# A change to a kernel

A Trainium2 kernel in raw Bass. Each change is traced through the code before it is run; then its result is given, and at the end why.

## The inputs

From the reference program:

~~~python
D_MODEL = 1024
BATCH = 1
SEQ = 256
DEPTH = 1
DEC_BATCH = 1
DEC_SEQ = 1024
PAST_LEN = 128
SSD_D_INNER = 1024
SSD_HEAD_DIM = 64
SSD_N_HEADS = SSD_D_INNER // SSD_HEAD_DIM
SSD_N_GROUPS = 2
SSD_D_STATE = 64
SSD_CONV = 5
SSD_CHUNK = 128
SSD_CONV_DIM = SSD_D_INNER + 2 * SSD_N_GROUPS * SSD_D_STATE
ATTN_HEADS = 8
ATTN_HEAD_DIM = 64
ATTN_V_DIM = 2 * ATTN_HEAD_DIM
ATTN_QK_WIDTH = ATTN_HEADS * 2 * ATTN_HEAD_DIM
ATTN_V_WIDTH = ATTN_HEADS * ATTN_V_DIM
Q_BLOCK = 128
REL_BUCKETS = 32
REL_MAX_DIST = 128
PEER_N_KEYS = 128
PEER_N_EXPERTS = PEER_N_KEYS * PEER_N_KEYS
PEER_HEADS = 8
PEER_D_KEY = 128
PEER_TOPK = 16
PEER_TOKEN_BLOCK = 128
IN_WIDTH = SSD_D_INNER + SSD_CONV_DIM + 2 * SSD_N_HEADS + 2 * ATTN_QK_WIDTH + ATTN_V_WIDTH + 2 * D_MODEL
EPS = 1e-6
kernel_name = "hybrid_ssd_diffattn_peer_encoder"
~~~

The reference program's inputs, by name, type and shape:

~~~text
x_prompt: float32 [1, 256, 1024]
x_sample: float32 [1, 1024, 1024]
rel_bias: float32 [32, 8]
norm1_gain: float32 [1, 1024]
w_in: float32 [1, 1024, 7456]
conv_w: float32 [1, 5, 1, 1280]
conv_b: float32 [1, 1280]
dt_bias_f: float32 [1, 16]
dt_bias_b: float32 [1, 16]
a_log_f: float32 [1, 16]
a_log_b: float32 [1, 16]
d_skip: float32 [1, 16]
ssd_norm_gain: float32 [1, 1024]
w_ssd_proj: float32 [1, 1024, 1024]
q_norm_gain: float32 [1, 64]
k_norm_gain: float32 [1, 64]
lambda_q1: float32 [1, 64]
lambda_k1: float32 [1, 64]
lambda_q2: float32 [1, 64]
lambda_k2: float32 [1, 64]
subln_gain: float32 [1, 128]
w_attn_proj: float32 [1, 1024, 1024]
w_out: float32 [1, 1024, 1024]
norm2_gain: float32 [1, 1024]
peer_w_q: float32 [1, 1024, 1024]
peer_sub_keys: float32 [1, 2, 128, 64]
peer_u: float32 [1, 16384, 1024]
peer_v: float32 [1, 16384, 1024]
~~~

## The kernel

This version passes the check below. Parts that the changes do not touch are left out, as marked.

~~~python
import math
from contextlib import ExitStack
import concourse.bass as bass
from concourse import mybir
F32 = mybir.dt.float32
U32 = mybir.dt.uint32
ALU = mybir.AluOpType
ACT = mybir.ActivationFunctionType
AX = mybir.AxisListType
P = 128
D = 1024
DC = D // P
PROMPT, SAMPLE = 256, 1024
T = PROMPT + SAMPLE
TB = T // P
SEQS = ((0, PROMPT), (PROMPT, SAMPLE))
SPANS = ((0, 512), (512, 512), (1024, 256))
EPS = 1e-6
SSD_HEADS, SSD_HD, STATE = 16, 64, 64
HEADS, HD = 8, 64
CONV = 5
CONV_TILES = 10
ROW_Z, ROW_XBC, ROW_Q, ROW_K, ROW_GS, ROW_GA = 0, 1024, 2304, 3328, 4352, 5376
PROJ_TILES = 50
# ... lines 25 to 32 left out
    def __init__(self, eng, sem, base=0):
        self.eng, self.sem, self.n = eng, sem, base
# ... lines 35 to 54 left out
def constants(nc, ctx):
    c = Consts(nc)
    c.ident = ctx.enter_context(nc.sbuf_tensor("ident", [P, P], F32))
    c.ones = ctx.enter_context(nc.sbuf_tensor("ones", [P, P], F32))
    c.exchange = ctx.enter_context(nc.sbuf_tensor("exchange", [P, P], F32))
    filled = ctx.enter_context(nc.semaphore("c_filled"))
    shaped = ctx.enter_context(nc.semaphore("c_shaped"))
    with nc.Block() as block:
        @block.gpsimd
        def _(pool):
            pool.memset(c.ones[:], 1.0).then_inc(filled, 1)
            pool.wait_ge(filled, 1)
            pool.affine_select(out=c.ident[:], in_=c.ones[:], compare_op=ALU.is_equal, fill=0.0, base=0,
                               pattern=[[-1, P]], channel_multiplier=1).then_inc(shaped, 1)
            pool.affine_select(out=c.exchange[:], in_=c.ones[:], compare_op=ALU.is_equal, fill=0.0, base=1 - P,
                               pattern=[[1, P]], channel_multiplier=1).then_inc(shaped, 1)
            pool.wait_ge(shaped, 2)
    return c
def project(nc, c, x, gain1, w_feat, w_v, w_dt, feat, v_tok, dt_tok):
    with ExitStack() as ctx:
        sb = lambda n, s, d=F32: ctx.enter_context(nc.sbuf_tensor(n, s, d))
        sem = c.semaphore
        FR = mybir.dt.float32r
        PASSES = ((0, 0), (0, 1), (1, 0))
        x_in = [sb(f"x_in{b}", [P, D]) for b in range(2)]
# ... lines 80 to 91 left out
        turned = [ctx.enter_context(nc.psum_tensor(f"turned{b}", [P, 4, P], F32)) for b in range(2)]
# ... lines 93 to 96 left out
        ms_done, x_scaled, x_turned = sem("p_ms_done"), sem("p_x_scaled"), sem("p_x_turned")
# ... lines 98 to 104 left out
        stored = [c.software_semaphore(f"p_stored{b}") for b in range(2)]
# ... lines 106 to 111 left out
        with nc.Block() as block:
# ... lines 113 to 238 left out
            def _(pe):
                def tile_part(s, b, half):
                    t0, tn = SPANS[s]
                    if s == 0 and half == 0:
                        pe.wait_ge(w_lo, b + 1)
                    if b == 0 and half == 0:
                        for q in range(2):
                            pe.wait_ge(x_lo[q], (t0 + tn) // P)
# ... lines 247 to 253 left out
                for n in range(TB):
# ... lines 255 to 257 left out
                    for q in range(2):
# ... lines 259 to 262 left out
                        last.then_inc(x_turned, 1)
# ... lines 264 to 293 left out
            def _(pool):
                def part_lo(piece, b, hi, lo):
                    pool.wait_ge(w_hi, piece + 1)
                    nc.gpsimd.tensor_tensor(lo, raw[b][:], hi.bitcast(F32), ALU.subtract).then_inc(w_lo, 1)
                def x_part_lo(n):
                    at = (slice(None), slice(0, 4), slice(n * P, (n + 1) * P))
                    pool.wait_ge(x_hi, 2 * n + 1)
                    nc.gpsimd.tensor_tensor(xn[1][at], xt[0][:], xn[0][at].bitcast(F32), ALU.subtract).then_inc(x_lo[0], 1)
# ... lines 302 to 309 left out
                nc.gpsimd.tensor_tensor(wdt[1][:], wdt_raw[:], wdt[0][:].bitcast(F32), ALU.subtract).then_inc(dt_lo, 1)
                def store(n, b, i):
                    pool.wait_ge(evacuated[b], i + 1)
                    pool.dma_start(feat[bass.ds(n * P, P), :], out[b][:]).then_inc(stored[b], 16)
# ... lines 314 to 335 left out
def ssd(nc, c, feat, dt_tok, conv_w, conv_b, vec32, d_col, gain, yn_feat):
    QUADS, C4 = 4, 4 * SSD_HD
    EB = 4
    PADW = 2 * (CONV - 1) + T
    CONVW = PADW - (CONV - 1)
    CONV_AT = ((0, 0, PROMPT), (PROMPT + 4, PROMPT, SAMPLE))
    steps = []
    for t0, n in SEQS:
# ... lines 344 to 367 stand in the diff
        a = sb("a", [P, TB, 32])
        ncs = sb("ncs", [P, 2, TB, 16])
        wst = sb("wst", [P, 2, TB, 16])
        dec = sb("dec", [P, TB, 16])
        xpad = [sb(f"xpad{j}", [P, PADW]) for j in range(2)]
        cacc = [sb(f"cacc{j}", [P, CONVW]) for j in range(2)]
        bT, cT = sb("bT", [P, T]), sb("cT", [P, T])
        b_tok = sb("b_tok", [P, TB, P])
# ... lines 376 to 410 stand in the diff
        z_done, dve_q = sem("s_z_done"), sem("s_dve_q")
        sq_done, sum_done, root_done = sem("s_sq_done"), sem("s_sum_done"), sem("s_root_done")
        norm_done, out_stored, sem_recip = sem("s_norm_done"), sem("s_out_stored"), sem("s_recip_done")
        ncs_f = ncs.rearrange("p d c h -> p d (c h)")
        wst_f = wst.rearrange("p d c h -> p d (c h)")
        row_b = ROW_XBC + D
        with nc.Block() as block:
            @block.sync
            def _(sp):
# ... lines 420 to 423 left out
                sp.dma_start(v32[:], vec32.unsqueeze(0).broadcast_to([P, 2, 32])).then_inc(small_in, 16)
                with nc.allow_non_contiguous_dma(reason="32 step sizes of a token"):
                    sp.dma_start(dt[:], dt_tok.rearrange("(c p) n -> p c n", p=P)).then_inc(small_in, 16)
                sp.wait_ge(masks, 1)
                for j in range(2):
                    for at, t0, n in CONV_AT:
                        sp.dma_start(xpad[j][:, at + 2:at + 2 + n],
                                     feat[row_b + j * P:row_b + (j + 1) * P, t0:t0 + n]).then_inc(bc_in, 16)
                def load_x(q, j):
                    for at, t0, n in CONV_AT:
                        row = ROW_XBC + (2 * q + j) * P
                        sp.dma_start(xpad[j][:, at + 2:at + 2 + n], feat[row:row + P, t0:t0 + n]).then_inc(x_in, 16)
# ... lines 436 to 442 stand in the diff
                sp.wait_ge(act_a, 3)
                for g in range(2):
                    for half in range(2):
                        sp.dma_start(cdup[64 * half:64 * half + 64, g, :], cT[64 * g:64 * g + 64, :]).then_inc(dup_in, 16)
                for j in range(2):
# ... lines 448 to 461 stand in the diff
                sp.wait_ge(out_stored, 8 * 16)
            @block.gpsimd
            def _(pool):
                for j in range(2):
# ... lines 466 to 471 stand in the diff
                    out=out[:], in_=in_[:], compare_op=op, fill=fill, base=0, pattern=[[l, P]], channel_multiplier=k)
                sel(upto, c.ones, ALU.is_ge, 0.0, 1, -1)
# ... lines 474 to 489 stand in the diff
                    weigh(0, k)
                for n in range(LAST):
                    for qn, k in ahead(STEPS_AT, n):
                        if qn < QUADS:
                            weigh(qn, k)
            @block.scalar
            def _(act):
                act.wait_ge(small_in, 96)
                act.wait_ge(dve_a, 2)
                for j, dst in enumerate((bT, cT)):
# ... lines 500 to 502 left out
                    ins.then_inc(act_a, 1)
                act.wait_ge(dve_a, 3)
                nc.scalar.activation(tmp[1][:], tmp[0][:], ACT.Abs).then_inc(act_a, 1)
                act.wait_ge(act_a, 3)
                nc.scalar.activation(tmp[1][:], tmp[1][:], ACT.Exp, scale=-1.0).then_inc(act_a, 1)
                nc.scalar.activation(acol[:], v32[:, 1, :], ACT.Exp).then_inc(act_a, 1)
                act.wait_ge(dve_a, 4)
                nc.scalar.activation(tmp[3][:], tmp[2][:], ACT.Ln).then_inc(act_a, 1)
                act.wait_ge(dve_a, 5)
# ... lines 512 to 521 stand in the diff
                    nc.scalar.activation(cbT[:, k // TB, k % TB, :], py[k % 2][:, 0:P], ACT.Copy).then_inc(act_a, 1)
                def silu_x(q):
                    for j in range(2):
                        act.wait_ge(conv_done, 2 * q + j + 1)
                        for at, t0, n in CONV_AT:
                            ins = nc.scalar.activation(xT[q % 2][j][:, t0:t0 + n], cacc[j][:, at:at + n], ACT.Silu,
# ... lines 528 to 575 stand in the diff
                        act.wait_ge(sum_done, k - 1)
# ... lines 577 to 583 stand in the diff
                pe.wait_ge(act_a, 1)
                for ch in range(TB):
                    if ch >= 2:
# ... lines 587 to 626 stand in the diff
                    if q:
                        pe.wait_ge(scanned, q * NS + k)
                    elif k >= 2:
                        pe.wait_ge(scanned, k - 1)
                    bank = state_bank[1] if q else state_bank[0][k % 2]
                    for d, ch in enumerate(steps[k]):
                        last = nc.tensor.matmul(bank[64 * d:64 * d + 64, :], b_tok[:, ch, 64 * g:64 * g + 64], xw[k % 2][d][:],
                                                start=True, stop=True)
                    last.then_inc(states_done, 1)
                def outputs(n):
                    q, ch = divmod(n, TB)
                    if ch == 0:
                        pe.wait_ge(scanned, (q + 1) * NS)
                    pe.wait_ge(m_done, n + 1)
                    pe.wait_ge(ce_done, n + 1)
                    if n >= 2:
# ... lines 643 to 655 stand in the diff
                    states(0, k)
# ... lines 657 to 670 stand in the diff
                for k in range(8):
# ... lines 672 to 679 stand in the diff
            def _(dve):
                pa = Chain(dve, dve_a)
                dve.wait_ge(small_in, 96)
                dve.wait_ge(bc_in, 64)
# ... lines 684 to 696 left out
                def tap(q, i):
                    j, k = divmod(i, CONV)
                    if k == 0:
                        dve.wait_ge(x_in, (q + 1) * 64)
                        if q:
                            dve.wait_ge(silu_done, 2 * (q - 1) + j + 1)
                        else:
                            dve.wait_ge(act_a, j + 1)
# ... lines 705 to 715 left out
                nc.vector.tensor_tensor(tf[0], dt[:], v32[:, 0:1, :].broadcast_to([P, TB, 32]), ALU.add).then_inc(dve_a, 1)
                dve.wait_ge(act_a, 4)
                nc.vector.tensor_scalar(tf[2], tf[1], 1.0, None, ALU.add).then_inc(dve_a, 1)
                dve.wait_ge(act_a, 6)
# ... lines 720 to 722 left out
                dq.link(nc.vector.tensor_tensor(tf[2], tf[2], dt[:], ALU.add))
                dq.link(nc.vector.tensor_tensor(tf[3], tf[3], dt[:], ALU.add))
                dq.link(nc.vector.reciprocal(tf[2], tf[2]))
                dq.link(nc.vector.tensor_tensor(tf[3], tf[3], tf[2], ALU.mult))
                dq.link(nc.vector.tensor_tensor(tf[3], tf[3], tf[1], ALU.mult))
                dq.link(nc.vector.tensor_scalar(tf[0], tf[0], 0.0, None, ALU.max))
                dq.link(nc.vector.tensor_tensor(dt[:], tf[3], tf[0], ALU.add))
# ... lines 730 to 735 stand in the diff
                dve.wait_ge(pe_a, TB + 2)
# ... lines 737 to 743 stand in the diff
                dve.wait_ge(act_a, 8)
                for d in range(2):
                    ins = nc.vector.tensor_tensor(wst[:, d], wst[:, d], dt[:, :, 16 * d:16 * d + 16], ALU.mult)
# ... lines 747 to 765 stand in the diff
                        dve.wait_ge(scanned, q * NS + k)
                    for d, ch in enumerate(steps[k]):
                        r = slice(64 * d, 64 * d + 64)
                        ins = nc.vector.tensor_tensor(h4(scan_t[r, :]), h4(prev[q % 2][r, ch, :]),
                                                      dec[r, ch, 4 * q:4 * q + 4].unsqueeze(2).broadcast_to([64, 4, 64]), ALU.mult)
                    dq.step(ins)
                def advance(q, k):
                    dq.settle()
                    dve.wait_ge(states_done, q * NS + k + 1)
                    bank = state_bank[1] if q else state_bank[0][k % 2]
                    for d, ch in enumerate((steps[k][0] + 1, steps[k][1] - 1)):
                        r = slice(64 * d, 64 * d + 64)
                        ins = nc.vector.tensor_tensor(prev[q % 2][r, ch, :], scan_t[r, :], bank[r, :], ALU.add)
                    ins.then_inc(scanned, 1)
                def matrix(n):
                    q, ch = divmod(n, TB)
                    nc.vector.tensor_tensor(ecs[n % EB][:], ecs[n % EB][:],
# ... lines 783 to 789 stand in the diff
                def add_skip(n):
                    q, ch = divmod(n, TB)
                    dve.wait_ge(y_done, n + 1)
                    for j in range(2):
                        ins = nc.vector.scalar_tensor_tensor(
                            out=y_all[:, 2 * q + j, ch * P:(ch + 1) * P], in0=xT[q % 2][j][:, ch * P:(ch + 1) * P],
                            scalar=dcol[:, 2 * q + j:2 * q + j + 1], in1=py[n % 2][:, j * P:(j + 1) * P],
                            op0=ALU.mult, op1=ALU.add)
                    ins.then_inc(y_read, 1)
                def gate_quad(q):
# ... lines 800 to 819 stand in the diff
                    for qn, i in ahead(TAPS_AT, n):
                        if qn + 1 < QUADS:
                            tap(qn + 1, i)
                    for qn, k in scans[:1]:
                        advance(qn, k)
                    if 0 < n <= LAST:
# ... lines 826 to 830 left out
                    for qn, k in scans[1:]:
                        advance(qn, k)
                    if n % TB == 2 and n > TB:
                        gate_quad(n // TB - 1)
# ... lines 835 to 846 stand in the diff
                                                       in1=cacc[g][:, 0:T], op0=ALU.mult, op1=ALU.mult).then_inc(norm_done, 1)
def attention(nc, c, feat, v_tok, rel_bias, bucket_hot, q_gain, k_gain, lam_vecs, sub_gain, o_feat):
    LEFT = SAMPLE - P
    STRIP = LEFT + SAMPLE
    RT = 2 * SAMPLE
    blocks = []
    groups = []
    for t0, n in SEQS:
# ... lines 855 to 868 left out
    EB = 5
    LAG = 3
    POOLED = 640
    assert NB % EB == 0 and NG == 3
    with ExitStack() as ctx:
        sb = lambda n, s, d=F32: ctx.enter_context(nc.sbuf_tensor(n, s, d))
        ps = lambda n, s: ctx.enter_context(nc.psum_tensor(n, s, F32))
        sem = c.semaphore
# ... lines 877 to 881 left out
        ROWS = 32 * len(SPANS)
        half_one = sb("half_one", [P, 2 * ROWS - 2])
        col_one = sb("col_one", [P, 2 * ROWS - 1])
        FR = mybir.dt.float32r
# ... lines 886 to 912 left out
        sums = tr[0].rearrange("p a b -> p (a b)")[0:ROWS, :]
# ... lines 914 to 920 left out
        root_in, root_done, rinv_done = sem("a_root_in"), sem("a_root_done"), sem("a_rinv_done")
        rinv_hi, rinv_lo = sem("a_rinv_hi"), sem("a_rinv_lo")
        picked, spread, spread_read = sem("a_picked"), sem("a_spread"), sem("a_spread_read")
        sc_done = [sem(f"a_sc_done{m}") for m in range(2)]
        sc_read = [sem(f"a_sc_read{m}") for m in range(2)]
        nmx_done, exp_done, dve_q = sem("a_nmx_done"), sem("a_exp_done"), sem("a_dve_q")
# ... lines 927 to 933 left out
        with nc.Block() as block:
            @block.sync
            def _(sp):
                for dst, src in ((rel[:], rel_bias), (hot, bucket_hot), (qg[:], q_gain), (kg[:], k_gain), (sg_[:], sub_gain)):
                    sp.dma_start(dst, src).then_inc(small_in, 16)
                sp.dma_start(lamv[:], lam_vecs.unsqueeze(0).broadcast_to([P, 4, HD])).then_inc(small_in, 16)
                for j in range(4, 16):
                    sp.wait_ge(pre_sq, j - 3)
                    sp.dma_start(landing[j % 4], feat[ROW_Q + j * P:ROW_Q + (j + 1) * P, :]).then_inc(pre_in[j % 4], 16)
# ... lines 943 to 974 left out
            def _(pool):
# ... lines 976 to 986 left out
                for s in range(len(SPANS)):
                    pool.affine_select(out=by_half, in_=by_half, compare_op=ALU.not_equal, fill=1.0, base=-32 * s,
                                       pattern=[[-2, 16], [-1, 2], [0, 64]], channel_multiplier=1)
                    pool.affine_select(out=pick_o[:], in_=pick_o[:], compare_op=ALU.not_equal, fill=1.0, base=-32 * s,
                                       pattern=[[-1, HEADS], [0, P]], channel_multiplier=1).then_inc(pool_c, 1)
# ... lines 992 to 1011 left out
            def _(act):
# ... lines 1013 to 1036 left out
                def keep_output(g, h):
                    q0, qn = groups[g][0], groups[g][1]
# ... lines 1039 to 1047 left out
                def head(h, first=False):
# ... lines 1049 to 1088 left out
            def _(pe):
# ... lines 1090 to 1103 left out
                def spread_norms(h):
# ... lines 1105 to 1108 left out
                    for r in range(6):
                        t0, tn = SPANS[r % 3]
                        if r >= 4:
                            pe.wait_ge(spread_read, 6 * h + r - 3)
                        for j in range(2):
                            rows = slice(32 * (r % 3), 32 * (r % 3) + 32)
# ... lines 1115 to 1117 left out
                def scores(n, h):
                    q0, k0, keys = blocks[n][:3]
                    kn = min(512, keys)
                    for s in range(0, keys, 512):
                        for m in range(2):
                            rows = slice(64 * m, 64 * m + 64)
# ... lines 1124 to 1138 left out
                def values(g, h, part=0, parts=1):
                    _, qn, k0, keys = groups[g]
# ... lines 1141 to 1154 left out
                def head(h, first=False, more=True):
# ... lines 1156 to 1193 left out
                for r in range(3 * HEADS):
                    t0, tn = SPANS[r % 3]
                    if r >= 4:
                        pe.wait_ge(spread_read, 6 * HEADS + r - 3)
                    for j in range(2):
                        rows = slice(32 * (r % 3), 32 * (r % 3) + 32)
# ... lines 1200 to 1299 left out
    FR = mybir.dt.float32r
# ... lines 1301 to 1303 left out
        sb = lambda n, s, d=F32: ctx.enter_context(nc.sbuf_tensor(n, s, d))
        sem = c.semaphore
# ... lines 1306 to 1442 left out
        sb = lambda n, s, d=F32: ctx.enter_context(nc.sbuf_tensor(n, s, d))
        ps = lambda n, s: ctx.enter_context(nc.psum_tensor(n, s, F32))
        sem = c.semaphore
# ... lines 1446 to 1477 left out
        x_in = [sem(f"r_x_in{b}") for b in range(2)]
# ... lines 1479 to 1486 left out
        shift_done, exp_done, turned, kept, stored = (sem(f"r_{n}") for n in ("shift_done", "exp_done", "turned", "kept", "stored"))
# ... lines 1488 to 1580 left out
                def keep_turned(n):
                    act.wait_ge(turned, n + 1)
                    nc.scalar.activation(out[:, :, n * P:(n + 1) * P], turn_ps[:, 0:3, :], ACT.Copy).then_inc(kept, 1)
# ... lines 1584 to 1803 left out
def spread_gates(nc, c, routed, gates):
# ... lines 1805 to 1808 left out
    ROWS = 3
# ... lines 1810 to 1814 left out
        sb = lambda n, s, d=F32: ctx.enter_context(nc.sbuf_tensor(n, s, d))
        sem = c.semaphore
# ... lines 1817 to 1820 left out
        first = [sb(f"g_first{b}", [P, GRP, KEYS]) for b in range(RING)]
# ... lines 1822 to 1948 left out
def experts(nc, c, xn2_feat, h_tok, hn_tok, gates, gain2_row, expert_tok, gate_tok, u_exp, v_exp, u_rows, y):
    FR = mybir.dt.float32r
    PAIRS = KEYS // 2
    SPAN = ((0, TD // 2), (TD // 2, TD // 2))
# ... lines 1953 to 1955 left out
    HELD = 4
    ORING = 4
    OT, RT = 2 * DB, 2 * (DB - 1)
    NEAR = DB
    RB = 2 * GB
# ... lines 1961 to 1963 left out
    ring = lambda t: t if t < 2 * HELD else t - 2
    bank = lambda t, odd: (RT * odd + ring(t)) % ORING
    assert 2 * RT % ORING == 0 and RB % GB == 0 and TURN % 2 == 0
    with ExitStack() as ctx:
        sb = lambda n, s, d=F32: ctx.enter_context(nc.sbuf_tensor(n, s, d))
        ps = lambda n, s: ctx.enter_context(nc.psum_tensor(n, s, F32))
        sem = c.semaphore
# ... lines 1971 to 1978 left out
        row = [sb(f"e_row{m}", [P, D]) for m in range(RB)]
# ... lines 1980 to 1987 left out
        x_in = [sem(f"e_x_in{k}") for k in range(DC)]
# ... lines 1989 to 2027 left out
                def ahead(p, first=False, more=True):
                    sp.wait_ge(u_lo, 2 * p + 2)
                    load_u(2 * p + 3, 1)
                    if not first:
                        sp.wait_ge(v_lo, 2 * p + 1)
                        load_v(2 * p + 1)
                    sp.wait_ge(v_lo, 2 * p + 2)
                    load_v(2 * p + 2)
                    sp.wait_ge(wt_done, NQ * p + 3)
                    load_g(2 * p + 2, 0)
                    if more:
                        sp.wait_ge(u_lo, 2 * p + 3)
                        load_u(2 * p + 4, 0)
                    sp.wait_ge(wt_done, NQ * p + 4)
                    load_g(2 * p + 3, 1)
# ... lines 2043 to 2340 left out
def encoder_block(nc, a, y):
    def scratch(name, shape):
        return nc.dram_tensor(name, shape, F32, kind="Internal").ap()
    feat = scratch("feat_dram", (PROJ_TILES * P, T))
# ... lines 2345 to 2350 left out
    with ExitStack() as ctx:
        expert_tok = ctx.enter_context(nc.sbuf_tensor("expert_tok", [P, GB, KEYS], U32))
        gate_tok = ctx.enter_context(nc.sbuf_tensor("gate_tok", [P, GB, KEYS], F32))
        with ExitStack() as front:
# ... lines 2355 to 2362 left out
            with nc.sbuf_tensor("xn2", [P, DC, T], F32) as xn2, nc.sbuf_tensor("wo", [P, DC, D], F32) as wo:
# ... lines 2364 to 2378 left out
    first = (0, 1, 2, 3, 4, 5, 6, 7, 8, 12, 16, 23, 32, 46, 64, 91)
# ... lines 2380 to 2431 left out
~~~

## The check

Each version is built for the chip and then run in the instruction-level simulator with its race detector on. The run must end, and the outputs must be finite and agree with the reference within bounds. A version can fail by a data race, a semaphore race, a deadlock, NaN or inf, wrong values, a read of memory that it has not written, or a refusal by the build. The simulator fills memory that was never written with NaN and refuses most reads of bytes that still belong to an earlier tile.

## Change 1, to the kernel above

~~~diff
--- before.py
+++ after.py
@@ -344,24 +344,28 @@
         lo, hi = t0 // P, (t0 + n) // P
         steps += [(lo + j, hi - 1 - j) for j in range(hi - lo - 1)]
     NS = len(steps)
-    EARLY = (2, 5)
     TURN_ORDER = [0, 1]
     for j in range(4):
         TURN_ORDER += [2 + j, TB - 1 - j]
     LAST = QUADS * TB
-    SILU_AT = 3
-    TURNS_AT = {4 + j: (2 * j, 2 * j + 1) for j in range(TB // 2)}
+    SILU_AT, SILU_Z_AT = 3, 7
+    UNITS = TB // 2
+    TURNS_AT = {4 + j: (j,) for j in range(UNITS)}
     TAPS_AT = {4: (0,), 5: (1,), 6: (2,), 7: (3,), 8: (4,), 9: (5,), 10: (6,), 11: (7, 8), 12: (9,)}
     STEPS_AT = {5: (0,), 6: (1,), 7: (2,), 8: (3,), 9: (4, 5), 10: (6,), 11: (7,)}
     def ahead(table, n):
         q, at = divmod(n, TB)
         return [(q + 1, i) for i in table.get(at, ())] + [(q, i) for i in table.get(at + TB, ()) if q]
+    FR = mybir.dt.float32r
     with ExitStack() as ctx:
         sb = lambda n, s, d=F32: ctx.enter_context(nc.sbuf_tensor(n, s, d))
         ps = lambda n, s: ctx.enter_context(nc.psum_tensor(n, s, F32))
         sem = c.semaphore
         upto, since = sb("upto", [P, P]), sb("since", [P, P])
-        neg = [sb(f"neg{d}", [P, P]) for d in range(2)]
+        neg = [sb(f"neg{d}", [P, P], FR) for d in range(2)]
+        ident_r = sb("ident_r", [P, P], FR)
+        pick_r = sb("pick_r", [P, 2 * TB], FR)
+        rows = sb("rows", [P, 4, 512], FR)
         cw, cb = sb("cw", [P, CONV_TILES, CONV]), sb("cb", [P, CONV_TILES])
         dcol, gcol = sb("dcol", [P, 8]), sb("gcol", [P, 8])
         dt = sb("dt", [P, TB, 32])
@@ -376,35 +380,42 @@
         cdup = sb("cdup", [P, 2, T])
         cbT = sb("cbT", [P, 2, TB, P])
         xT = [[sb(f"xT{j}", [P, T]) for j in range(2)], [bT, cT]]
-        zT = [[sb(f"zT{b}{j}", [P, T]) for j in range(2)] for b in range(2)]
+        zT = [sb(f"zT{j}", [P, T]) for j in range(2)]
         x_tok = [sb(f"x_tok{b}", [P, TB, C4]) for b in range(2)]
         xw = [[sb(f"xw{j}{d}", [P, C4]) for d in range(2)] for j in range(2)]
         after, before, zero = (t[:, 0:P] for t in (xw[0][0], xw[0][1], xw[1][0]))
+        neg_f = [t[:, P:2 * P] for t in (xw[0][0], xw[0][1])]
+        pick_f = xw[1][0][:, P:P + 2 * TB]
         spare = x_tok[1].rearrange("p a b -> p (a b)")
         tmp = [spare[:, 320 * j:320 * (j + 1)].rearrange("p (a b) -> p a b", b=32) for j in range(4)]
         acol = spare[:, 1280:1312]
         v32 = spare[:, 1312:1376].rearrange("p (a b) -> p a b", b=32)
         prev = [sb(f"prev{b}", [P, TB, C4]) for b in range(2)]
         scan_t = sb("scan_t", [P, C4])
-        e = [[sb(f"e{b}{d}", [P, 4, P]) for d in range(2)] for b in range(EB)]
+        e_all = sb("e_all", [P, 2 * EB, 4, P])
+        e = [[e_all[:, 2 * b + d] for d in range(2)] for b in range(EB)]
+        a_set = e_all.rearrange("p (d q) h m -> p d (q h) m", d=2)
         ecs = [sb(f"ecs{b}", [P, 4, P]) for b in range(EB)]
         y_all = sb("y_all", [P, 8, T])
-        seg = [[ps(f"seg{b}{d}", [P, 4, P]) for d in range(2)] for b in range(2)]
-        pcs = [ps(f"pcs{b}", [P, 4, P]) for b in range(2)]
+        seg = ps("seg", [P, 4, 512])
+        turn_bank = [ps(f"turn_bank{b}", [P, 512]) for b in range(2)]
         py = [ps(f"py{b}", [P, 512]) for b in range(2)]
-        sg = [seg[0][0], seg[0][1], seg[1][0], seg[1][1]]
-        sums = seg
-        turn_bank = [t.rearrange("p a b -> p (a b)")[:, 0:C4] for t in sg], pcs[0].rearrange('p a b -> p (a b)')[:, 0:C4]
-        state_bank = [t[:, 0:C4] for t in py], pcs[1].rearrange('p a b -> p (a b)')[:, 0:C4]
+        state_bank = [t[:, 0:C4] for t in py], turn_bank[1][:, 0:C4]
+        first = [seg[:, j, :] for j in range(4)] + [t[:] for t in turn_bank]
+        ring = [seg[:, j, :] for j in range(3)]
+        plain = seg[:, 3, :]
+        place = {ch: i for i, ch in enumerate(TURN_ORDER)}
         small_in, bc_in = sem("s_small_in"), sem("s_bc_in")
         masks = sem("s_masks")
         dve_a, act_a, pe_a = sem("s_dve_a"), sem("s_act_a"), sem("s_pe_a")
         dup_in = sem("s_dup_in")
-        x_in, z_in = sem("s_x_in"), [sem(f"s_z_in{b}") for b in range(2)]
+        x_in, z_in = sem("s_x_in"), sem("s_z_in")
         quad_done, conv_done, silu_done = sem("s_quad_done"), sem("s_conv_done"), sem("s_silu_done")
         x_turned, x_tok_done = sem("s_x_turned"), sem("s_x_tok_done")
         xw_done, states_done, scanned = sem("s_xw_done"), sem("s_states_done"), sem("s_scanned")
         masked, exp_done = sem("s_masked"), sem("s_exp_done")
+        a_spread, row_sums = sem("s_a_spread"), sem("s_row_sums")
+        row_hi, row_lo = sem("s_row_hi"), sem("s_row_lo")
         cs_done, ecs_done, ce_done = sem("s_cs_done"), sem("s_ecs_done"), sem("s_ce_done")
         m_done, y_done, y_read = sem("s_m_done"), sem("s_y_done"), sem("s_y_read")
         conv_step, wst_ready = sem("s_conv_step"), sem("s_wst_ready")
@@ -436,7 +447,7 @@
                 def load_z(q):
                     for j in range(2):
                         row = ROW_Z + (2 * q + j) * P
-                        sp.dma_start(zT[q % 2][j][:], feat[row:row + P, :]).then_inc(z_in[q % 2], 16)
+                        sp.dma_start(zT[j][:], feat[row:row + P, :]).then_inc(z_in, 16)
                 for j in range(2):
                     sp.wait_ge(dve_a, j + 1)
                     load_x(0, j)
@@ -448,14 +459,14 @@
                     sp.wait_ge(conv_done, j + 1)
                     load_x(1, j)
                 load_z(0)
-                load_z(1)
                 for q in range(2, QUADS):
                     for j in range(2):
                         sp.wait_ge(conv_done, 2 * (q - 1) + j + 1)
                         load_x(q, j)
-                for q in range(2, QUADS):
                     sp.wait_ge(quad_done, q - 1)
-                    load_z(q)
+                    load_z(q - 1)
+                sp.wait_ge(quad_done, QUADS - 1)
+                load_z(QUADS - 1)
                 for k in range(8):
                     sp.wait_ge(norm_done, k + 1)
                     sp.dma_start(yn_feat[k * P:(k + 1) * P, :], y_all[:, k, :]).then_inc(out_stored, 16)
@@ -466,6 +477,7 @@
                     pool.memset(xpad[j][:], 0.0)
                 for b in range(2):
                     pool.memset(prev[b][:], 0.0)
+                pool.memset(pick_f[:], 0.0)
                 pool.memset(zero[:], 0.0).then_inc(masks, 1)
                 pool.wait_ge(masks, 1)
                 sel = lambda out, in_, op, fill, l, k: pool.affine_select(
@@ -474,16 +486,27 @@
                 sel(since, c.ones, ALU.is_ge, 0.0, -1, 1)
                 sel(after, c.ones, ALU.is_gt, 0.0, -1, 1)
                 sel(before, c.ones, ALU.is_gt, 0.0, 1, -1)
-                sel(neg[0], zero, ALU.is_ge, -1e30, 1, -1)
-                sel(neg[1], zero, ALU.is_ge, -1e30, -1, 1).then_inc(masks, 1)
+                sel(neg_f[0], zero, ALU.is_ge, -1e30, 1, -1)
+                sel(neg_f[1], zero, ALU.is_ge, -1e30, -1, 1).then_inc(masks, 1)
+                picks = pick_f.rearrange("p (d c) -> p d c", d=2)
+                for j in range(2):
+                    pool.affine_select(out=picks, in_=picks, compare_op=ALU.not_equal, fill=1.0, base=-64 * j,
+                                       pattern=[[-32, 2], [-1, TB]], channel_multiplier=1).then_inc(masks, 1)
+                    pool.wait_ge(masks, 3 + j)
+                pool.memset(e_all[:], 0.0).then_inc(masks, 1)
+                for d in range(2):
+                    nc.gpsimd.tensor_copy(neg[d][:], neg_f[d])
+                nc.gpsimd.tensor_copy(ident_r[:], c.ident[:])
+                nc.gpsimd.tensor_copy(pick_r[:], pick_f).then_inc(masks, 1)
+                pool.wait_ge(masks, 6)
                 pool.wait_ge(wst_ready, 1)
                 def weigh(q, k):
-                    pool.wait_ge(x_tok_done, q * TB + min(2 * (k + 1), TB))
+                    pool.wait_ge(x_tok_done, q * UNITS + min(k + 1, UNITS))
                     if q * NS + k >= 2:
                         pool.wait_ge(states_done, q * NS + k - 1)
                     for d, ch in enumerate(steps[k]):
                         ins = nc.gpsimd.tensor_tensor(
-                            xw[k % 2][d].rearrange("p (h e) -> p h e", h=4), x_tok[q % 2][:, ch, :].rearrange("p (h e) -> p h e", h=4),
+                            xw[k % 2][d].rearrange("p (h e) -> p h e", h=4), x_tok[q % 2][:, place[ch], :].rearrange("p (h e) -> p h e", h=4),
                             wst[:, d, ch, 4 * q:4 * q + 4].unsqueeze(2).broadcast_to([P, 4, 64]), ALU.mult)
                     ins.then_inc(xw_done, 1)
                 for k in range(NS):
@@ -512,10 +535,10 @@
                 nc.scalar.activation(tmp[1][:], tmp[2][:], ACT.Ln).then_inc(act_a, 1)
                 act.wait_ge(pe_a, TB + 6)
                 for d in range(2):
-                    nc.scalar.activation(wst_f[:, d, :], seg[1][d].rearrange("p a b -> p (a b)")[:, 0:160], ACT.Exp)
+                    nc.scalar.activation(wst_f[:, d, :], first[2 + d][:, 0:160], ACT.Exp)
                 for d in range(2):
                     ins = nc.scalar.activation(dec[64 * d:64 * d + 64].rearrange("p c h -> p (c h)"),
-                                               pcs[d].rearrange("p a b -> p (a b)")[64 * d:64 * d + 64, 0:160], ACT.Exp)
+                                               first[4 + d][64 * d:64 * d + 64, 0:160], ACT.Exp)
                 ins.then_inc(act_a, 1)
                 for k in range(2 * TB):
                     act.wait_ge(pe_a, TB + 6 + k + 1)
@@ -528,48 +551,46 @@
                                                        bias=cb[:, 2 * q + j:2 * q + j + 1])
                         ins.then_inc(silu_done, 1)
                 def silu_z(q):
-                    act.wait_ge(z_in[q % 2], (q // 2 + 1) * 32)
+                    act.wait_ge(z_in, (q + 1) * 32)
                     for j in range(2):
-                        ins = nc.scalar.activation(zT[q % 2][j][:], zT[q % 2][j][:], ACT.Silu)
+                        ins = nc.scalar.activation(zT[j][:], zT[j][:], ACT.Silu)
                     ins.then_inc(z_done, 1)
-                def keep_turned(q, i):
-                    act.wait_ge(x_turned, q * TB + i + 1)
-                    bank = turn_bank[0][i % 4] if q == 0 else turn_bank[1]
-                    nc.scalar.activation(x_tok[q % 2][:, TURN_ORDER[i], :], bank, ACT.Copy).then_inc(x_tok_done, 1)
+                def keep_turned(q, u):
+                    act.wait_ge(x_turned, q * UNITS + u + 1)
+                    bank = turn_bank[u % 2] if q == 0 else turn_bank[0]
+                    nc.scalar.activation(x_tok[q % 2][:, 2 * u:2 * u + 2, :].rearrange("p a b -> p (a b)"), bank[:],
+                                         ACT.Copy).then_inc(x_tok_done, 1)
                 def exp_sums(n):
                     act.wait_ge(cs_done, n + 1)
                     if n >= EB:
                         act.wait_ge(y_done, n - EB + 1)
-                    for d in range(2):
-                        r = slice(64 * d, 64 * d + 64)
-                        ins = nc.scalar.activation(ecs[n % EB][r], sums[n % 2][d][r], ACT.Exp)
-                    ins.then_inc(ecs_done, 1)
+                    nc.scalar.activation(ecs[n % EB].rearrange("p a b -> p (a b)"), plain, ACT.Exp).then_inc(ecs_done, 1)
                 def exp_decays(n):
                     q, ch = divmod(n, TB)
-                    act.wait_ge(masked, n + 1)
                     for d in range(2):
+                        act.wait_ge(masked, 2 * n + d + 1)
                         for h in range(4):
-                            ins = nc.scalar.activation(e[n % EB][d][:, h, :], e[n % EB][d][:, h, :], ACT.Exp,
+                            ins = nc.scalar.activation(e[n % EB][d][:, h, :], ring[(2 * n + d) % 3][:, h * P:(h + 1) * P], ACT.Exp,
                                                        bias=ncs[:, d, ch, 4 * q + h:4 * q + h + 1])
-                    ins.then_inc(exp_done, 1)
+                        ins.then_inc(exp_done, 1)
+                act.wait_ge(row_sums, 1)
+                nc.scalar.activation(rows[:], seg[:], ACT.Copy).then_inc(row_hi, 1)
                 silu_x(0)
-                for i in range(TB):
-                    keep_turned(0, i)
+                for u in range(UNITS):
+                    keep_turned(0, u)
                 for n in range(LAST):
                     q, at = divmod(n, TB)
                     exp_sums(n)
-                    if n:
-                        exp_decays(n - 1)
-                    if at == SILU_AT:
+                    exp_decays(n)
+                    if at == SILU_Z_AT:
                         silu_z(q)
-                        if q + 1 < QUADS:
-                            act.wait_ge(y_read, q * TB)
-                            silu_x(q + 1)
-                    for qn, i in ahead(TURNS_AT, n):
+                    if at == SILU_AT and q + 1 < QUADS:
+                        act.wait_ge(y_read, q * TB)
+                        silu_x(q + 1)
+                    for qn, u in ahead(TURNS_AT, n):
                         if qn < QUADS:
                             act.wait_ge(y_done, (qn - 1) * TB)
-                            keep_turned(qn, i)
-                exp_decays(LAST - 1)
+                            keep_turned(qn, u)
                 act.wait_ge(quad_done, QUADS)
                 for k in range(8):
                     if k >= 2:
@@ -577,7 +598,7 @@
                     nc.scalar.activation(xT[0][k % 2][:], y_all[:, k, :], ACT.Square).then_inc(sq_done, 1)
                 for g in range(2):
                     act.wait_ge(root_done, 2 * g + 1)
-                    nc.scalar.activation(zT[0][g][:], zT[0][g][:], ACT.Sqrt).then_inc(root_done, 1)
+                    nc.scalar.activation(zT[g][:], zT[g][:], ACT.Sqrt).then_inc(root_done, 1)
             @block.tensor
             def _(pe):
                 pe.wait_ge(masks, 2)
@@ -587,40 +608,56 @@
                         pe.wait_ge(dve_a, 5 + ch - 1)
                     nc.tensor.transpose(py[ch % 2][:, 0:P], bT[:, ch * P:(ch + 1) * P], c.ident[:]).then_inc(pe_a, 1)
                 pe.wait_ge(dve_a, 5 + TB)
-                for bank, m, d in ((seg[0][0], upto, 0), (seg[0][1], since, 1), (seg[1][0], after, 0),
-                                   (seg[1][1], before, 1), (pcs[0], c.ones, 0), (pcs[1], c.ones, 1)):
-                    nc.tensor.matmul(bank.rearrange("p a b -> p (a b)")[:, 0:160], m[:],
+                for bank, m, d in zip(first, (upto, since, after, before, c.ones, c.ones), (0, 1, 0, 1, 0, 1)):
+                    nc.tensor.matmul(bank[:, 0:160], m[:],
                                      a[:, :, 16 * d:16 * d + 16], start=True, stop=True).then_inc(pe_a, 1)
                 pe.wait_ge(act_a, 2)
                 for k in range(2 * TB):
                     g, ch = k // TB, k % TB
-                    rows = slice(64 * g, 64 * g + 64)
+                    half = slice(64 * g, 64 * g + 64)
                     if k >= 2:
                         pe.wait_ge(act_a, 8 + k - 1)
-                    nc.tensor.matmul(py[k % 2][:, 0:P], bT[rows, ch * P:(ch + 1) * P], cT[rows, ch * P:(ch + 1) * P],
+                    nc.tensor.matmul(py[k % 2][:, 0:P], bT[half, ch * P:(ch + 1) * P], cT[half, ch * P:(ch + 1) * P],
                                      start=True, stop=True).then_inc(pe_a, 1)
+                    if k == 1:
+                        pe.wait_ge(a_spread, 1)
+                        pe.wait_ge(dve_a, 5 + TB + 2)
+                        pe.wait_ge(act_a, 8)
+                    if 1 <= k <= 16:
+                        head = k - 1
+                        for d, m in enumerate((upto, since)):
+                            last = nc.tensor.matmul(seg[:, head // 4, head % 4 * P:(head % 4 + 1) * P], a_set[:, d, head, :], m[:],
+                                                    start=(d == 0), stop=(d == 1))
+                        if head == 15:
+                            last.then_inc(row_sums, 1)
                 pe.wait_ge(act_a, 8 + 2 * TB)
                 pe.wait_ge(dve_a, 5 + TB + 3)
-                def turn_x(q, i):
-                    ch = TURN_ORDER[i]
-                    if q == 0 and i >= 4:
-                        pe.wait_ge(x_tok_done, i - 3)
+                def turn_x(q, u):
+                    if q == 0 and u >= 2:
+                        pe.wait_ge(x_tok_done, u - 1)
                     if q:
-                        pe.wait_ge(x_tok_done, q * TB + i)
-                    bank = turn_bank[0][i % 4] if q == 0 else turn_bank[1]
-                    for j in range(2):
-                        last = nc.tensor.transpose(bank[:, j * P:(j + 1) * P], xT[q % 2][j][:, ch * P:(ch + 1) * P], c.ident[:])
+                        pe.wait_ge(x_tok_done, q * UNITS + u)
+                    bank = turn_bank[u % 2] if q == 0 else turn_bank[0]
+                    for i, ch in enumerate(TURN_ORDER[2 * u:2 * u + 2]):
+                        for j in range(2):
+                            last = nc.tensor.transpose(bank[:, (2 * i + j) * P:(2 * i + j + 1) * P],
+                                                       xT[q % 2][j][:, ch * P:(ch + 1) * P], c.ident[:])
                     last.then_inc(x_turned, 1)
                 def cumulate(n):
                     q, ch = divmod(n, TB)
-                    if n >= 2:
-                        pe.wait_ge(masked, n - 1)
-                    for d, m in enumerate((upto, since)):
-                        for h in range(4):
-                            at = 16 * d + 4 * q + h
-                            last = nc.tensor.matmul(sums[n % 2][d][:, h, :], a[:, ch, at:at + 1].broadcast_to([P, P]), m[:],
-                                                    start=True, stop=True)
-                    last.then_inc(cs_done, 1)
+                    if n:
+                        pe.wait_ge(ecs_done, n)
+                    nc.tensor.matmul(plain[0:64, :], pick_r[:, ch:ch + 1].broadcast_to([P, 64]), rows[:, q, :], start=True, stop=True)
+                    nc.tensor.matmul(plain[64:P, :], pick_r[:, TB + ch:TB + ch + 1].bitcast(F32).broadcast_to([P, 64]),
+                                     rows[:, q, :].bitcast(F32), start=True, stop=True).then_inc(cs_done, 1)
+                    for d in range(2):
+                        at = 2 * n + d
+                        if at >= 3:
+                            pe.wait_ge(exp_done, at - 2)
+                        one = pick_r[:, d * TB + ch:d * TB + ch + 1]
+                        nc.tensor.matmul(ring[at % 3], one.broadcast_to([P, P]), rows[:, q, :], start=True, stop=False)
+                        nc.tensor.matmul(ring[at % 3].rearrange("p (a b) -> p a b", a=4), ident_r[:],
+                                         neg[d][:].unsqueeze(1).broadcast_to([P, 4, P]), start=False, stop=True).then_inc(masked, 1)
                 def states(q, k):
                     g = q // 2
                     pe.wait_ge(xw_done, q * NS + k + 1)
@@ -643,13 +680,14 @@
                         pe.wait_ge(y_read, n - 1)
                     for h in range(4):
                         o = py[n % 2][64 * (h % 2):64 * (h % 2) + 64, (h // 2) * P:(h // 2 + 1) * P]
-                        nc.tensor.matmul(o, x_tok[q % 2][:, ch, h * 64:(h + 1) * 64], e[n % EB][0][:, h, :], start=True, stop=False)
+                        nc.tensor.matmul(o, x_tok[q % 2][:, place[ch], h * 64:(h + 1) * 64], e[n % EB][0][:, h, :], start=True, stop=False)
                         last = nc.tensor.matmul(o, prev[q % 2][:, ch, h * 64:(h + 1) * 64], ecs[n % EB][:, h, :], start=False, stop=True)
                     last.then_inc(y_done, 1)
                 pe.wait_ge(silu_done, 2)
-                for i in range(TB):
-                    turn_x(0, i)
-                pe.wait_ge(x_tok_done, TB)
+                for u in range(UNITS):
+                    turn_x(0, u)
+                pe.wait_ge(masks, 6)
+                pe.wait_ge(row_lo, 1)
                 for n in range(2):
                     cumulate(n)
                 for k in range(NS):
@@ -657,14 +695,12 @@
                 for n in range(2, LAST + 3):
                     if n < LAST:
                         cumulate(n)
-                    turns = [(qn, i) for qn, i in ahead(TURNS_AT, n) if qn < QUADS]
-                    for qn, i in turns[:1]:
-                        pe.wait_ge(silu_done, 2 * (qn + 1))
-                        turn_x(qn, i)
+                    for qn, u in ahead(TURNS_AT, n):
+                        if qn < QUADS:
+                            pe.wait_ge(silu_done, 2 * (qn + 1))
+                            turn_x(qn, u)
                     if n >= 3:
                         outputs(n - 3)
-                    for qn, i in turns[1:]:
-                        turn_x(qn, i)
                     for qn, k in ahead(STEPS_AT, n):
                         if qn < QUADS:
                             states(qn, k)
@@ -672,8 +708,7 @@
                     g = k // 4
                     pe.wait_ge(sq_done, k + 1)
                     for s, (t0, tn) in enumerate(SPANS):
-                        bank = (seg[0][0], seg[0][1], seg[1][0], seg[1][1], pcs[0], pcs[1])[3 * g + s]
-                        last = nc.tensor.matmul(bank.rearrange("p a b -> p (a b)")[:, 0:tn], c.ones[:], xT[0][k % 2][:, t0:t0 + tn],
+                        last = nc.tensor.matmul(first[3 * g + s][:, 0:tn], c.ones[:], xT[0][k % 2][:, t0:t0 + tn],
                                                 start=(k % 4 == 0), stop=(k % 4 == 3))
                     last.then_inc(sum_done, 1)
             @block.vector
@@ -730,6 +765,13 @@
                 dq.link(nc.vector.tensor_tensor(a[:], dt[:], acol[:].unsqueeze(1).broadcast_to([P, TB, 32]), ALU.mult))
                 nc.vector.tensor_scalar(tf[2], dt[:], 2e-38, None, ALU.max)
                 nc.vector.tensor_scalar(a[:], a[:], -1.0, None, ALU.mult).then_inc(dve_a, 1)
+                dve.wait_ge(masks, 5)
+                dve.wait_ge(dve_a, 5)
+                for d in range(2):
+                    for j in range(2):
+                        ins = nc.vector.tensor_copy(a_set[:, d, :, 64 * j + 32 * d:64 * j + 32 * d + TB],
+                                                    a[:, :, 16 * d:16 * d + 16].rearrange("p c h -> p h c"))
+                ins.then_inc(a_spread, 1)
                 for ch in range(TB):
                     dve.wait_ge(pe_a, ch + 1)
                     nc.vector.tensor_copy(b_tok[:, ch, :], py[ch % 2][:, 0:P]).then_inc(dve_a, 1)
@@ -737,7 +779,7 @@
                 dve.wait_ge(act_a, 7)
                 for d in range(2):
                     nc.vector.scalar_tensor_tensor(
-                        out=ncs[:, d], in0=seg[0][d].rearrange("p a b -> p (a b)")[:, 0:160].rearrange("p (c h) -> p c h", h=16),
+                        out=ncs[:, d], in0=first[d][:, 0:160].rearrange("p (c h) -> p c h", h=16),
                         scalar=-1.0, in1=tmp[1][:, :, 16 * d:16 * d + 16], op0=ALU.mult, op1=ALU.add).then_inc(dve_a, 1)
                 for i in range(CONV):
                     tap(0, i)
@@ -747,19 +789,13 @@
                 ins.then_inc(dve_a, 1)
                 for i in range(CONV, 2 * CONV):
                     tap(0, i)
+                dve.wait_ge(row_hi, 1)
+                nc.vector.tensor_tensor(rows[64:P], seg[64:P], rows[64:P].bitcast(F32), ALU.subtract).then_inc(row_lo, 1)
                 dve.wait_ge(dup_in, 64)
                 dve.wait_ge(act_a, 8 + 2 * TB)
                 pa.n = 5 + TB + 3
                 pa.settle()
                 dve.nop().then_inc(wst_ready, 1)
-                def add_mask(n):
-                    dve.wait_ge(ecs_done, n + 1)
-                    if n >= EB:
-                        dve.wait_ge(y_done, n - EB + 1)
-                    for d in range(2):
-                        ins = nc.vector.tensor_tensor(e[n % EB][d][:], sums[n % 2][d][:],
-                                                      neg[d][:].unsqueeze(1).broadcast_to([P, 4, P]), ALU.add)
-                    ins.then_inc(masked, 1)
                 h4 = lambda ap: ap.rearrange("p (h e) -> p h e", h=4)
                 def decay(q, k):
                     if q * NS + k:
@@ -783,7 +819,7 @@
                                             cdup[:, q // 2:q // 2 + 1, ch * P:(ch + 1) * P].broadcast_to([P, 4, P]),
                                             ALU.mult).then_inc(ce_done, 1)
                     m = e[n % EB][0][:]
-                    dve.wait_ge(exp_done, n + 1)
+                    dve.wait_ge(exp_done, 2 * n + 2)
                     dq.link(nc.vector.tensor_tensor(m, m, e[n % EB][1][:], ALU.add))
                     nc.vector.tensor_tensor(m, m, cbT[:, q // 2:q // 2 + 1, ch, :].broadcast_to([P, 4, P]),
                                             ALU.mult).then_inc(m_done, 1)
@@ -800,20 +836,16 @@
                     dve.wait_ge(y_read, (q + 1) * TB)
                     dve.wait_ge(z_done, q + 1)
                     for j in range(2):
-                        ins = nc.vector.tensor_tensor(y_all[:, 2 * q + j, :], y_all[:, 2 * q + j, :], zT[q % 2][j][:], ALU.mult)
+                        ins = nc.vector.tensor_tensor(y_all[:, 2 * q + j, :], y_all[:, 2 * q + j, :], zT[j][:], ALU.mult)
                     ins.then_inc(quad_done, 1)
                 for k in range(NS):
                     decay(0, k)
                     tap(1, k)
                     advance(0, k)
-                    if k in EARLY:
-                        add_mask(EARLY.index(k))
                 tap(1, NS)
                 tap(1, NS + 1)
                 assert NS + 2 == 2 * CONV
                 for n in range(LAST + 3):
-                    if len(EARLY) <= n < LAST:
-                        add_mask(n)
                     scans = [(qn, k) for qn, k in ahead(STEPS_AT, n) if qn < QUADS]
                     for qn, k in scans[:1]:
                         decay(qn, k)
@@ -835,12 +867,11 @@
                 for g in range(2):
                     dve.wait_ge(sum_done, 4 * g + 4)
                     for s, (t0, tn) in enumerate(SPANS):
-                        bank = (seg[0][0], seg[0][1], seg[1][0], seg[1][1], pcs[0], pcs[1])[3 * g + s]
-                        ins = nc.vector.tensor_scalar(zT[0][g][:, t0:t0 + tn], bank.rearrange("p a b -> p (a b)")[:, 0:tn],
+                        ins = nc.vector.tensor_scalar(zT[g][:, t0:t0 + tn], first[3 * g + s][:, 0:tn],
                                                       1.0 / 512, EPS, ALU.mult, ALU.add)
                     ins.then_inc(root_done, 1)
                     dve.wait_ge(root_done, 2 * g + 2)
-                    nc.vector.reciprocal(cacc[g][:, 0:T], zT[0][g][:]).then_inc(sem_recip, 1)
+                    nc.vector.reciprocal(cacc[g][:, 0:T], zT[g][:]).then_inc(sem_recip, 1)
                     dve.wait_ge(sem_recip, g + 1)
                     for k in range(4 * g, 4 * g + 4):
                         nc.vector.scalar_tensor_tensor(out=y_all[:, k, :], in0=y_all[:, k, :], scalar=gcol[:, k:k + 1],
~~~

### Trace

1. The hunks in order.
- Tables: `EARLY` goes, `SILU_Z_AT = 7` and `UNITS = 5` arrive; turns go in pairs. New fp32r tiles `neg`, `ident_r`, `pick_r`, `rows`.
- `zT` becomes one pair; `e` becomes views of `e_all`, with `a_set` over the same bytes; PSUM becomes `seg` (4 banks), `turn_bank` (2), `py` (2).
- Semaphores `a_spread`, `row_sums`, `row_hi`, `row_lo`; a single `z_in`.
- sync: `load_z(q)` waits for the quad before.
- gpsimd: picks, clearing of `e_all`, fp32r copies, `masks` up to 6; `weigh` reads through `place`.
- scalar: `rows` copy, paired turns, `exp_sums` from `plain`, `exp_decays` from `ring` with `exp_done` per direction.
- tensor: row sums, new `cumulate` with the mask added by matmul, paired turns.
- vector: `a_spread`, `row_lo`; `add_mask` and its calls removed; `matrix` waits `exp_done` 2n+2.

2. Space. PSUM is 4+2+2 = 8 banks, exactly the memory. In SBUF `rows` adds 8 KiB, `ident_r` 512 B and `pick_r` 80 B, while two `zT` tiles of 5 KiB go. That shrinks.

3. Pool start. `neg_f` is columns 128:256 of `xw[0][*]` and `pick_f` is columns 128:148 of `xw[1][0]`, clear of `after`, `before` and `zero`. `masks`: 1 clearing, 2 negs, 3 and 4 picks, 5 `e_all`, 6 copies. The copies follow `pool.wait_ge(masks, 3 + j)` with j=1, so their sources are complete. The first `weigh` follows `pool.wait_ge(masks, 6)`. Closed.

4. Row sums. `a_set` for direction d and head h places `a` in columns 64j+32d+ch, so output row 64j+32d+ch holds that chunk's sum; the second direction adds to zero rows. Each bank opens its four head groups one after another, so a later `start` clears bits only. Are earlier readers of `seg` done? `pe.wait_ge(dve_a, 5 + TB + 2)` covers `ncs`, and `pe.wait_ge(act_a, 8)` covers `wst` and `dec`. ACT copies all rows, then DVE replaces rows 64..127 by the remainder after `row_hi`; PE waits `row_lo` before reading. A pick of ones at c+32d and c+32d+64 sums high and low parts. The half at partitions 64..127 runs as F32 through `bitcast`, avoiding an offset fp32r output. DVE takes one PSUM input. Closed.

5. Could the setup hang? `a_spread` needs `masks` 5, before the pool's `wst_ready` wait. PE's row sums need `act_a` 8, which ACT reaches from `pe_a` TB+6, before this loop. ACT does `row_hi` before `silu_x(0)`, and DVE waits for it only after the quad's taps. No cycle.

6. Ring. For at = 3 (n=1, d=1) PE waits `exp_done` 1, the reader of at = 0 in the same bank. For n=20, at = 41 waits 39, the reader of at = 38. The last, at = 79, waits 77. Each is exactly the third before it. `plain` is reused after `ecs_done` n. ACT's e slots: `exp_sums(n)` waits `y_done` n-3 first, which covers `e[n % 4]` too. `cumulate(n)` needs `exp_sums(n-1)`, hence `y_done` n-4 at most, issued in PE trip n-2. No cycle.

7. Turns. Units are (0,1), (2,9), (3,8), (4,7), (5,6); `steps` starts (0,1), (2,9), (3,8), so `min(k + 1, UNITS)` is right. In trip 4 PE waits `silu_done` 4, from ACT trip 3, which needs only `cumulate(3)`. `turn_bank[1]` becomes the later state bank after `x_tok_done` 5. Does the overwrite of `cT` by `silu_x(1)` still follow the `cdup` DMAs? It waits `conv_done`, whose taps come after `dve.wait_ge(dup_in, 64)`. Closed.

8. z. `load_z(1)` waits `quad_done` 1, reached in DVE trip 12; ACT needs it in trip 17. `load_x(3, ...)` sits behind that wait, but quad 3's taps begin in trip 14. `load_z(3)` follows trip 32, before ACT's trip 37. Counts 32 per quad match. No hang.

9. The removed block carried waits. `add_mask(n)` held `dve.wait_ge(ecs_done, n + 1)`. The old DVE loop ran `add_mask(n)` ahead of its matrix work, so that wait also ordered DVE behind `exp_sums`. `matrix(n)` begins with no wait: after `q, ch = divmod(n, TB)` it issues `nc.vector.tensor_tensor(ecs[n % EB][:], ecs[n % EB][:],`. Its only printed wait, `dve.wait_ge(exp_done, 2 * n + 2)`, comes after that instruction. Who now orders the read of `ecs[n % EB]` after ACT's write?

10. For n=0: DVE's `advance(0, k)` waits `states_done`, and PE issued those states after `cumulate(1)`, which waited `ecs_done` 1. Ordered by transitivity.

11. For n=1: DVE last waited on `exp_done` 2 in `matrix(0)`. ACT's order is `exp_sums(0)`, `exp_decays(0)`, `exp_sums(1)`, so that count says only that `exp_decays(0)` ended. PE's `ecs_done` 2 wait lies in `cumulate(2)`, after all states of quad 0, so `scanned` and `states_done` give nothing. Taps and scans in the main loop start at trips 4 and 5. `y_done` gives nothing either: `outputs(m-3)` follows `cumulate(m)`, which waited `ecs_done` m, but nothing of that kind exists before trip 3. So DVE may read and overwrite `ecs[1]` while ACT is writing it, or before. The Trainium skill's overview says the engines run in parallel and synchronize only through semaphores.

12. The call site under `if 0 < n <= LAST:` (lines 826 to 830) is left out. In the old code a wait for `ecs_done` there would have been redundant behind `add_mask`. No printed DVE line waits on `ecs_done` any more.

13. Forecast. Ring, row sums, turns and z are sound. The first fault is the lost `ecs_done` ordering: DVE's first instruction of `matrix(1)` against ACT's `exp_sums(1)` on `ecs[1]`. No printed semaphore orders them, so the race detector should report it. A read of unwritten bytes would be another face of the same fault. The remaining doubt is the unseen call site.

Verdict before the run: it fails with a data race (chance of passing: 12 in 100).

### Result

The version failed with a data race.

~~~text
RaceCondition: Single-core race (core 0)
READ(ecs1) without proper synchronization with prior op WRITE(ecs1) which is Activation instruction #182, but this READ is only synchronized with Activation instructions through #181.
Prior Instruction I-2273 : ACT Activation wait:S[s_cs_done]>=2 out=[dt.float32@ecs1_set:[[512, 128], [1, 512]]] in=[dt.float32@seg_set+1536:[[2048, 128], [1, 512]], 0, 1, 0] func=ActivationFunctionType.Exp  update:S[s_ecs_done]++1
Current Instruction I-4241 : DVE TensorTensor out=[dt.float32@ecs1_set:[[512, 128], [1, 512]]] in=[dt.float32@ecs1_set:[[512, 128], [1, 512]], dt.float32@cdup_set+128:[[2560, 128], [0, 4], [1, 128]]] op=AluOpType.mult  update:S[s_ce_done]++1
~~~

## Trying a fix

Steps 9 and 11 found it: I-4241 is `matrix(1)`'s first multiply, reading `ecs1` ordered only through Activation #181, while I-2273, `exp_sums(1)`, is #182. `matrix(n)` must wait for `ecs_done` n+1 before that multiply, replacing the wait lost with `add_mask`.

~~~diff
--- before.py
+++ after.py
@@ -816,4 +816,5 @@
                 def matrix(n):
                     q, ch = divmod(n, TB)
+                    dve.wait_ge(ecs_done, n + 1)
                     nc.vector.tensor_tensor(ecs[n % EB][:], ecs[n % EB][:],
                                             cdup[:, q // 2:q // 2 + 1, ch * P:(ch + 1) * P].broadcast_to([P, 4, P]),
~~~

`exp_sums(n)` raises `ecs_done` to n+1 once its write is complete, so every multiply now follows its source. No new cycle arises: the same `matrix(n)` call already waits for `exp_done` 2n+2, which ACT reaches only after issuing `exp_sums(n)`. Slot reuse stays guarded by `y_done`. No space is added. The remaining risk is a later race or a numerical error in the new fp32r sums that this race hid. Chance of passing: 85 in 100.

The patched version passed the check.

The run confirms that the added wait closes the race and that no later failure was hidden behind it; the patched version was not run on a chip. The patch cures the fault: the multiply now follows the completion of the `exp_sums(n)` it reads. It gives up no part of the change and only the premature start, since the same call waits for `exp_done` 2n+2 anyway. No printed line shows another place to mend.

## Why change 1 failed

The deciding rule, from the overview of the Trainium skill, is that engines run in parallel and synchronize only through semaphores. Before the change, the wait at the head of `add_mask(n)` stood earlier on the vector queue and so protected the in-place multiply in `matrix(n)` as well. A chip is exposed too: the vector engine may read `ecs[1]` before or during its write. No run on a chip shows wrong values.

The trace in hindsight. Steps 9 and 11 decided it and hold: the removed wait, then n=1 with the earlier `exp_done` count as the last bound.

Step 10's order for n=0 agrees with `ecs1` being the first tile reported.

Step 12 rested on left-out lines; the result settles that nothing there orders this pair.

Step 7 says that ACT trip 3 needs only `cumulate(3)`. That is too short: `silu_x(1)` in that trip also waits for `conv_done` 3 and 4. DVE raises those counts with the taps of quad 1 before its main loop, and that work needs states that PE issues before trip 2, `silu_x(0)`, which ACT issues before its loop, and the loads of `load_x(1, j)`, so no cycle arises.

Steps 4 to 8 found ring, row sums, turns and z sound; the patched version keeps those lines and passes the simulator, which settles nothing about a chip.

To carry over. When a change removes a block from an engine's queue, list each wait in it and find the later instructions on that queue that relied on it; a wait on a neighbouring semaphore covers the producer's instructions only up to that increment.
